# A change to a kernel

A Trainium2 kernel in Tile. Each change is traced through the code before it is run; then its result is given, and at the end why.

## The inputs

From the reference program:

~~~python
D_MODEL = 1024
BATCH = 1
SEQ = 1024
DEPTH = 1
GRID_W = 64
CTX_LEN = 256
NORM_EPS = 1e-6
RW_HEADS = 4
RW_HD = 64
RW_W = RW_HEADS * RW_HD
RW_DECAY_RANK = 64
RW_ICLR_RANK = 64
RW_GATE_RANK = 128
RW_GN_EPS = 64e-5
RW_SPLITS = [RW_W, 2 * RW_W, 3 * RW_W, 3 * RW_W + RW_DECAY_RANK, 3 * RW_W + RW_DECAY_RANK + RW_ICLR_RANK]
RW_COLS = 3 * RW_W + RW_DECAY_RANK + RW_ICLR_RANK + RW_GATE_RANK
SSM_HEADS = 8
SSM_HD = 64
SSM_W = SSM_HEADS * SSM_HD
SSM_GROUPS = 2
SSM_STATE = 64
SSM_CHUNK = 128
SSM_CONV = 3
SSM_CONV_CH = SSM_W + 2 * SSM_GROUPS * SSM_STATE
SSM_COLS = SSM_W + SSM_CONV_CH + SSM_HEADS
GLA_HEADS = 4
GLA_DK = 32
GLA_DV = 64
GLA_KW = GLA_HEADS * GLA_DK
GLA_VW = GLA_HEADS * GLA_DV
GLA_GATE_RANK = 16
GLA_TAU = 16.0
GLA_CHUNK = 64
GLA_COLS = 2 * GLA_KW + GLA_VW + GLA_GATE_RANK + GLA_VW
IN_COLS = RW_COLS + SSM_COLS + GLA_COLS
MIX_W = RW_W + SSM_W + GLA_VW
N_GROUPS = 4
EXPERTS_PER_GROUP = 4
N_EXPERTS = N_GROUPS * EXPERTS_PER_GROUP
TOP_K = 2
~~~

The reference program's inputs, by name, type and shape:

~~~text
x: float32 [1, 1024, 1024]
c: float32 [1, 1024]
ctx: float32 [1, 256, 1024]
c_ctx: float32 [1024]
ada_w: float32 [1, 1024, 6144]
ada_b: float32 [1, 6144]
norm1_g: float32 [1, 1024]
norm2_g: float32 [1, 1024]
w_in: float32 [1, 1024, 3096]
w_out: float32 [1, 1024, 1024]
rw_mu_prev: float32 [1, 1024]
rw_mu_next: float32 [1, 1024]
rw_w0: float32 [1, 2, 256]
rw_w2: float32 [1, 2, 64, 256]
rw_a0: float32 [1, 2, 256]
rw_a2: float32 [1, 2, 64, 256]
rw_g2: float32 [1, 128, 256]
rw_k_k: float32 [1, 256]
rw_k_a: float32 [1, 256]
rw_r_k: float32 [1, 256]
rw_gn_g: float32 [1, 256]
rw_gn_b: float32 [1, 256]
ssm_conv_w: float32 [1, 3, 3, 768]
ssm_conv_b: float32 [1, 768]
ssm_dt_bias: float32 [1, 2, 8]
ssm_a_log: float32 [1, 2, 8]
ssm_d: float32 [1, 8]
ssm_norm_g: float32 [1, 512]
gla_ga2: float32 [1, 2, 16, 128]
gla_gb: float32 [1, 2, 128]
gla_norm_g: float32 [1, 256]
moe_rg_w: float32 [1, 1024, 4]
moe_rg_b: float32 [1, 4]
moe_re_w: float32 [1, 1024, 16]
moe_re_b: float32 [1, 16]
moe_w1: float32 [1, 16, 1024, 512]
moe_w3: float32 [1, 16, 1024, 512]
moe_w2: float32 [1, 16, 512, 1024]
final_g: float32 [1024]
~~~

## The kernel

This version passes the check below. Parts that the changes do not touch are left out, as marked.

~~~python
import math
from contextlib import ExitStack
import concourse.bass as bass
import concourse.tile as tile
from concourse import mybir
from concourse._compat import with_exitstack
import concourse._compat as _compat
def _quiet(msg, *args, **kwargs):
    pass
_compat.warn_once_per_call_stack = _quiet
_compat.log.warn_once_per_call_stack = _quiet
F = mybir.dt.float32
FR = mybir.dt.float32r
I32 = mybir.dt.int32
U32 = mybir.dt.uint32
AF = mybir.ActivationFunctionType
OP = mybir.AluOpType
AX = mybir.AxisListType
PSUM = bass.MemoryType.PSUM
DRAM = bass.MemoryType.DRAM
D = 1024
NK = 8
TC = 256
TL = 1024
TT = TC + TL
EPS = 1e-6
KAPPA = math.exp(-0.5)
def dap(src, off, ap):
    return bass.AP(tensor=src.tensor, offset=src.offset + off, ap=ap)
def ranges(lat_only):
    r = [] if lat_only else [(0, 256)]
    return r + [(256, 768), (768, 1280)]
class Net:
    pass
def sigma(eng, out, t):
    eng.tensor_scalar(out, t, 0.5, 0.5, op0=OP.mult, op1=OP.add)
def consts(g):
    nc, P = g.nc, g.pers
    g.ident = P.tile([128, 128], F, name="ident")
    jp = P.tile([128, 128], F, name="jp")
    nc.gpsimd.iota(jp, pattern=[[1, 128]], base=0, channel_multiplier=-1, allow_small_or_imprecise_dtypes=True)
    nc.vector.tensor_scalar(g.ident, jp, 0.0, None, op0=OP.is_equal)
    g.jp = jp
    g.onesm = P.tile([128, 128], F, name="onesm")
    nc.vector.memset(g.onesm, 1.0)
    g.blk64 = P.tile([128, 128], F, name="blk64")
# ... lines 47 to 49 left out
    g.epsc = P.tile([128, 4], F, name="epsc")
# ... lines 51 to 54 left out
def params(g):
    nc, P, a = g.nc, g.pers, g.a
    rows = g.st.tile([128, 128], F, name="prow")
    rows2 = g.st.tile([128, 128], F, name="prow2")
    nc.vector.memset(rows, 0.0)
    nc.vector.memset(rows2, 0.0)
    g.col = {}
    at = [0, 0]
    def add(k, name, src, n):
        t = (rows, rows2)[k]
        g.col[name] = (k, at[k])
        nc.gpsimd.dma_start(t[at[k]:at[k] + n, :], dap(src, 0, [[128, n], [1, 128]]))
        at[k] += n
    add(0, "n1", a["norm1_g"], 8)
    add(0, "n2", a["norm2_g"], 8)
    add(0, "adab", a["ada_b"], 48)
    add(0, "mup", a["rw_mu_prev"], 8)
    add(0, "mun", a["rw_mu_next"], 8)
    add(0, "w0", a["rw_w0"], 4)
    add(0, "a0", a["rw_a0"], 4)
    add(0, "kk", a["rw_k_k"], 2)
    add(0, "ka", a["rw_k_a"], 2)
    add(0, "rk", a["rw_r_k"], 2)
    add(0, "gng", a["rw_gn_g"], 2)
    add(0, "gnb", a["rw_gn_b"], 2)
    add(0, "gb", a["gla_gb"], 2)
    add(0, "glan", a["gla_norm_g"], 2)
    add(0, "ssmn", a["ssm_norm_g"], 4)
    add(1, "cw", a["ssm_conv_w"], 54)
    add(1, "cb", a["ssm_conv_b"], 6)
    g.pc = P.tile([128, 2, 128], F, name="pc")
    ps = g.ps.tile([128, 512], F, tag="tp", name="pst")
    nc.tensor.transpose(ps[:, 0:128], rows, g.ident)
    nc.tensor.transpose(ps[:, 128:256], rows2, g.ident)
    nc.vector.tensor_copy(g.pc.rearrange("p a b -> p (a b)"), ps[:, 0:256])
    def col(name, j=0, n=1):
        k, o = g.col[name]
        return g.pc[:, k, o + j:o + j + n]
    g.c = col
    g.hb = P.tile([128, 8], F, name="hb")
    k, o = g.col["w0"]
    nc.vector.tensor_scalar(g.hb, g.pc[:, 0, o:o + 8], 0.5, None, op0=OP.mult)
    nc.vector.tensor_scalar(g.pc[:, 1, 0:60], g.pc[:, 1, 0:60], 0.5, None, op0=OP.mult)
    g.mu0 = P.tile([128, 8], F, name="mu0")
    nc.vector.scalar_tensor_tensor(g.mu0, col("mup", 0, 8), -1.0, col("mun", 0, 8), op0=OP.mult, op1=OP.subtract)
    nc.vector.tensor_scalar_add(g.mu0, g.mu0, 1.0)
def conditions(g):
    nc, P, a = g.nc, g.pers, g.a
    rows = g.st.tile([16, 128], F, name="crow")
    for j, n in enumerate(("c", "c_ctx")):
        nc.sync.dma_start(rows[8 * j:8 * j + 8, :], dap(a[n], 0, [[128, 8], [1, 128]]))
    ps = g.ps.tile([128, 512], F, tag="tp", name="pcd")
    nc.tensor.transpose(ps[:, 0:16], rows, g.ident[0:16, 0:16])
    cr = ps[:, 0:16].rearrange("p (j k) -> p k j", j=2)
    g.sg = sg = P.tile([128, 8, 2], F, name="csig")
    nc.scalar.activation(sg, cr, AF.Tanh, scale=0.5)
    sigma(nc.vector, sg, sg)
    nc.vector.tensor_mul(sg, sg, cr)
    g.cond = P.tile([128, 8, 2, 2], FR, name="cond")
    hi, lo = g.cond[:, :, 0, :], g.cond[:, :, 1, :]
    nc.vector.tensor_copy(hi, sg)
    nc.vector.tensor_sub(lo, sg, hi.bitcast(F))
    g.mods = P.tile([128, 48, 2], F, name="mods")
def ada_first(g, gr):
    nc = g.nc
    ps = g.ps.tile([128, 512], F, tag="gm", name="psa1")
    for k in range(8):
        if k % 4 == 0:
            w = g.st.tile([128, 4, 512], F, tag="aw", name="aw", bufs=3)
            nc.sync.dma_start(w, dap(g.a["ada_w"], 128 * 6144 * k + 512 * gr, [[6144, 128], [128 * 6144, 4], [1, 512]]))
        nc.tensor.matmul(ps[0:2, :], g.sg[:, k, :], w[:, k % 4, :], start=k == 0, stop=k == 7)
    row = g.st.tile([2, 512], F, name="arow", tag="arow", bufs=2)
    nc.vector.tensor_copy(row, ps[0:2, :])
    return row
def ada_first_mods(g, gr, row):
    nc = g.nc
    pt = g.ps.tile([128, 4, 2], F, tag="tp", name="psat1")
    for j in range(4):
        nc.tensor.transpose(pt[:, j], row[:, 128 * j:128 * j + 128], g.ident[0:2, 0:2])
    nc.vector.tensor_add(g.mods[:, 4 * gr:4 * gr + 4, :], pt,
                         g.c("adab", 4 * gr, 4)[:, :, None].to_broadcast([128, 4, 2]))
def ada(g, grs):
    nc = g.nc
    for gr in grs:
        ps = g.ps.tile([128, 512], F, tag="mm", name="psa")
        for j in range(4):
            c0 = 512 * gr + 128 * j
            hi, lo = load_split(g, [(c0, c0 + 128)], src=g.a["ada_w"], ncol=6144)
            o = ps[0:4, 128 * j:128 * j + 128]
            for k in range(8):
                cond = g.cond[:, k].rearrange("p q c -> p (q c)")
                nc.tensor.matmul(o, cond, hi[:, k, :], start=k == 0, stop=False)
                nc.tensor.matmul(o, cond, lo[:, k, :], start=False, stop=k == 7)
        pt = g.ps.tile([128, 4, 2, 2], F, tag="mm", name="psat")
        for j in range(4):
            row = g.wst.tile([4, 128], F, name="modrow", tag="modrow", bufs=2)
            nc.vector.tensor_copy(row, ps[0:4, 128 * j:128 * j + 128])
            nc.tensor.transpose(pt[:, j].rearrange("p q c -> p (q c)"), row, g.ident[0:4, 0:4])
        m = g.mods[:, 4 * gr:4 * gr + 4, :]
        nc.vector.tensor_add(m, pt[:, :, 0, :], g.c("adab", 4 * gr, 4)[:, :, None].to_broadcast([128, 4, 2]))
        nc.vector.tensor_add(m, m, pt[:, :, 1, :])
def rows_x(g, tls):
    nc = g.nc
    for tl in tls:
        src, r0 = (g.a["ctx"], tl * 128) if tl < 2 else (g.a["x"], (tl - 2) * 128)
        x = g.st.tile([128, D], F, tag="xt", name="xt", bufs=3)
        nc.sync.dma_start(x, dap(src, r0 * D, [[D, 128], [1, D]]))
        rs = g.st.tile([128, 1], F, tag="rs", name="rs", bufs=4)
        sq = g.st.tile([128, D], F, tag="rsq", name="rsq", bufs=1)
        nc.scalar.activation(sq, x, AF.Square, accum_out=rs)
        nc.scalar.activation(rs, rs, AF.Sqrt, scale=1.0 / D, bias=g.epsc[:, 0:1])
        nc.vector.reciprocal(rs, rs)
        nc.vector.tensor_scalar(x, x, rs, None, op0=OP.mult)
        for hf in range(2):
            pt = g.ps.tile([128, 4, 128], F, tag="mm", name="pth")
            for j in range(4):
                nc.tensor.transpose(pt[:, j, :], x[:, (4 * hf + j) * 128:(4 * hf + j + 1) * 128], g.ident)
            dst = g.xT[:, 4 * hf:4 * hf + 4, tl * 128:(tl + 1) * 128]
            if hf:
                nc.scalar.activation(dst, pt, AF.Copy)
            else:
                nc.vector.tensor_copy(dst, pt)
def norm1(g, ks):
    nc, P = g.nc, g.pers
    n, k0 = len(ks), ks[0]
    gs = P.tile([128, n, 2], F, name=f"gs1{k0}")
    nc.vector.scalar_tensor_tensor(gs, g.mods[:, 8 + k0:8 + k0 + n, :], 1.0,
                                   g.c("n1", k0, n)[:, :, None].to_broadcast([128, n, 2]), op0=OP.add, op1=OP.mult)
    for k in ks:
        for t, st in ((slice(0, TC), 1), (slice(TC, TT), 0)):
            x, hi = g.xT[:, k, t], g.hhi[:, k, t]
            s, b = gs[:, k - k0, st:st + 1], g.mods[:, k, st:st + 1]
            nc.scalar.activation(hi, x, AF.Identity, scale=s, bias=b)
            nc.vector.tensor_scalar(x, x, s, b, op0=OP.mult, op1=OP.add)
            (nc.gpsimd if k % 3 == 2 else nc.vector).tensor_sub(g.hlo[:, k, t], x, hi.bitcast(F))
def load_split(g, cols, src=None, ncol=3096, into=None):
    nc = g.nc
    src = g.a["w_in"] if src is None else src
    n = sum(b - a for a, b in cols)
    raw = g.wst.tile([128, 8, 128], F, tag="wraw", name="wraw", bufs=2)[:, :, 0:n]
    if into is None:
        hi = g.wst.tile([128, 8, 128], FR, tag="whi", name="whi", bufs=2)[:, :, 0:n]
        lo = g.wst.tile([128, 8, 128], FR, tag="wlo", name="wlo", bufs=2)[:, :, 0:n]
    else:
        hi, lo = into
    o = 0
    for a, b in cols:
        nc.sync.dma_start(raw[:, :, o:o + b - a], dap(src, a, [[ncol, 128], [128 * ncol, 8], [1, b - a]]))
        o += b - a
    nc.scalar.activation(hi, raw, AF.Copy)
    g.nsplit = getattr(g, "nsplit", 0) + 1
    (nc.gpsimd if g.nsplit % 2 else nc.vector).tensor_sub(lo, raw, hi.bitcast(F))
    return hi, lo
def mm3(nc, ps, whi, wlo, xhi, xlo):
    for k in range(8):
        nc.tensor.matmul(ps, whi(k), xhi(k), start=k == 0, stop=False)
        nc.tensor.matmul(ps, whi(k), xlo(k), start=False, stop=False)
        nc.tensor.matmul(ps, wlo(k), xhi(k), start=False, stop=k == 7)
def proj_ct(g, cols, lat_only, evac):
    hi, lo = load_split(g, cols)
    n = sum(b - a for a, b in cols)
    for t0, t1 in ranges(lat_only):
        ps = g.ps.tile([128, 512], F, tag="mm", name="psi")
        mm3(g.nc, ps[0:n, 0:t1 - t0], lambda k: hi[:, k, :], lambda k: lo[:, k, :],
            lambda k: g.hhi[:, k, t0:t1], lambda k: g.hlo[:, k, t0:t1])
        evac(ps, t0, t1)
def rw_proj(g, j):
    nc = g.nc
    lat_only = j in (0, 1, 7)
    u = g.tmp.tile([128, 1284], F, tag="u", name="u", bufs=1)
    for z in (0, 257, 1282):
        nc.gpsimd.memset(u[:, z:z + 1], 0.0)
    def evac(ps, t0, t1):
        o = 1 if t0 == 0 else 2
        nc.scalar.activation(u[:, t0 + o:t1 + o], ps[:, 0:t1 - t0], AF.Copy)
    proj_ct(g, [(128 * j, 128 * j + 128)], lat_only, evac)
    if j in (0, 1):
        g.rv = g.tmp.tile([128, 2, TT], F, tag="rv", name="rv", bufs=1)
    if j == 2:
        g.k2 = g.tmp.tile([128, 2, TT], F, tag="k2", name="k2", bufs=1)
    if j < 6:
        out = g.k2[:, j % 2] if j in (2, 3) else g.rv[:, j // 4]
    else:
        out = g.tmp.tile([128, TT], F, tag="wa", name="wa", bufs=1)
# ... lines 239 to 249 left out
SEGS = [(0, 256, (0, 0))] + [(256 + 256 * i, 256, (4 + 4 * i, 16 - 4 * i)) for i in range(4)]
HS = [slice(0, 64), slice(64, 128)]
def chunks(t):
    return t.rearrange("p (c t) -> p c t", t=64)
def flip(v, d):
    return v[:, ::-1, ::-1] if d else v
def rw_consts(g):
    nc, P = g.nc, g.pers
    g.wa2 = P.tile([128, 2, 256], F, name="wa2")
    nc.sync.dma_start(g.wa2[0:64], dap(g.a["rw_w2"], 0, [[256, 64], [64 * 256, 2], [1, 256]]))
    nc.sync.dma_start(g.wa2[64:128], dap(g.a["rw_a2"], 0, [[256, 64], [64 * 256, 2], [1, 256]]))
    g.g2 = P.tile([128, 256], F, name="g2")
    nc.sync.dma_start(g.g2, dap(g.a["rw_g2"], 0, [[256, 128], [1, 256]]))
    g.m01 = P.tile([128, 256], F, name="m01")
    nc.gpsimd.memset(g.m01, 1.0)
    nc.gpsimd.memset(chunks(g.m01)[:, :, 0:1], 0.0)
    g.mG = P.tile([128, 128], F, name="mG")
    for p0, c0, thr, op in ((0, 0, 0.0, OP.is_gt), (64, 0, -64.0, OP.is_gt), (0, 64, 64.0, OP.is_ge),
                            (64, 64, 0.0, OP.is_ge)):
        nc.vector.tensor_scalar(g.mG[p0:p0 + 64, c0:c0 + 64], g.jp[p0:p0 + 64, c0:c0 + 64], thr, None, op0=op)
    g.PC = P.tile([128, 4, 20], F, name="PC")
    g.PCx = P.tile([128, 20, 4, 2], F, name="PCx")
    nc.gpsimd.memset(g.PCx, 0.0)
    g.xD = g.dram.tile([128, 20, 512], F, name="xD")
    g.bktD = g.dram.tile([128, 20, 512], F, name="bktD")
    g.mrD = g.dram.tile([128, 20, 512], F, name="mrD")
    g.rD = g.dram.tile([128, 20, 256], F, name="rD")
    g.mabD = g.dram.tile([2, 128, 20, 128], F, name="mabD")
    g.sD = g.dram.tile([2, 128, 20, 128], F, name="sD")
    g.vtD = g.dram.tile([20, 64, 512], F, name="vtD")
    g.bvD = g.dram.tile([2, 128, TL], F, name="bvD")
    g.gtD = g.dram.tile([2, 128, TL], F, name="gtD")
    z = P.tile([32, 32], F, name="z32")
    nc.gpsimd.memset(z, 0.0)
    for b in range(2):
        for h in range(2):
            nc.sync.dma_start(g.sD[b, 64 * h + 32:64 * h + 64].rearrange("s p (d t) -> s (p d) t", d=2)[:, :, 0:32],
                              z[:, None, :].to_broadcast([32, 40, 32]))
def rw_norm(g, b, k):
    nc = g.nc
    kk = g.tmp.tile([128, TT], F, tag="kk", name="kk", bufs=1)
    nc.vector.tensor_scalar(kk, k, g.c("kk", b), None, op0=OP.mult)
    sqs = []
    for (t0, t1), tag in zip(ranges(False), ("AR", "AR", "BK")):
        n = t1 - t0
        sq = g.tmp.tile([128, 512], F, tag=tag, name="sqn", bufs=2)[:, 0:n]
        nc.scalar.activation(sq, kk[:, t0:t1], AF.Square)
        ps = g.ps.tile([128, 512], F, tag="tp", name="pskk")
# ... lines 298 to 302 left out
def rw_seg(g, b, s, r, k, v, wa, kk):
    nc = g.nc
    t0, n, pos = SEGS[s]
    T = lambda tag, bufs=2, w=256: g.tmp.tile([128, w], F, tag=tag, name=tag, bufs=bufs)
# ... lines 307 to 309 left out
    for d in range(2):
# ... lines 311 to 317 left out
        pt = g.ps.tile([128, 4, 128], F, tag="tp", name="ptv")
# ... lines 319 to 323 left out
        ps = g.ps.tile([128, 2, 256], F, tag="tp", name="psl")
# ... lines 325 to 360 left out
        G = T("G", 2, 1024).rearrange("p (c h t) -> p c h t", h=2, t=128)[:, 0:nch]
        for h in range(2):
            for c0 in range(0, nch, 4):
                pg = g.ps.tile([128, 4, 128], F, tag="gm", name="psg")
# ... lines 365 to 377 left out
        for c0 in range(0, nch, 4):
            pt = g.ps.tile([128, 4, 128], F, tag="gm", name="ptb")
# ... lines 380 to 383 left out
def rw_bonus(g, b, r, k, v):
    nc = g.nc
    for t0 in (0, 256, 512, 768):
        tt = slice(TC + t0, TC + t0 + 256)
        rk = g.tmp.tile([128, 256], F, tag="cum", name="rk", bufs=2)
        nc.vector.scalar_tensor_tensor(rk, r[:, tt], g.c("rk", b), k[:, tt], op0=OP.mult, op1=OP.mult)
        pb = g.ps.tile([128, 512], F, tag="tp", name="pbo")
        nc.tensor.matmul(pb[:, 0:256], g.blk64, rk, start=True, stop=True)
        bv = g.tmp.tile([128, 256], F, tag="cex", name="bv", bufs=2)
        nc.vector.tensor_mul(bv, pb[:, 0:256], v[:, tt])
        nc.sync.dma_start(g.bvD[b, :, t0:t0 + 256], bv)
def rw_gate(g, gl):
    nc = g.nc
    for b in range(2):
        for t0 in (0, 256, 512, 768):
            pg = g.ps.tile([128, 512], F, tag="tp", name="pgt")
            nc.tensor.matmul(pg[:, 0:256], g.g2[:, 128 * b:128 * b + 128], gl[:, TC + t0:TC + t0 + 256], start=True, stop=True)
            gt = g.tmp.tile([128, 256], F, tag="cum", name="gt", bufs=2)
            nc.scalar.activation(gt, pg[:, 0:256], AF.Copy)
            nc.sync.dma_start(g.gtD[b, :, t0:t0 + 256], gt)
def rw_inverse(g, bs, p0, p1):
    nc, W = g.nc, g.tmp
    U = 2 * (p1 - p0)
    NU = U * len(bs)
    n = 4 * NU
    m = n // 2
    Dm = W.tile([128, 32, 32], F, tag="Dm", name="Dm", bufs=1)
# ... lines 411 to 414 left out
    at = lambda w, h, i: (w * 2 + h) * NU + i * U
# ... lines 416 to 420 left out
    tmp = W.tile([128, 256], F, tag="sq", name="Dt", bufs=2)
# ... lines 422 to 427 left out
    DT = W.tile([128, 32, 32], F, tag="t2", name="DT", bufs=1)
    nc.vector.tensor_copy(DT[0:m], Dm[0:m].rearrange("p s t -> p t s"))
    dtD = g.dram.tile([m, 32, 32], F, tag="dtD", name="dtD", bufs=2)
    s2D = g.dram.tile([m, 32, 32], F, tag="s2D", name="s2D", bufs=2)
# ... lines 432 to 438 left out
    t1 = W.tile([128, 32, 32], F, tag="t1", name="t1", bufs=1)[:, 0:NU]
    t2 = W.tile([128, 32, 32], F, tag="t2", name="t2", bufs=1)[:, 0:NU]
# ... lines 441 to 446 left out
    for i0 in range(0, NU, 16):
        px = g.ps.tile([128, 16, 32], F, tag="gm", name="px")
        p2 = g.ps.tile([128, 16, 32], F, tag="gm", name="px2")
# ... lines 450 to 460 left out
def rw_step(g, p):
    nc = g.nc
    T = g.rw
    cd = T.tile([128, 2048], F, tag="cd", name="cd", bufs=2)
    X = cd[:, 0:512].rearrange("p (q h t) -> p q h t", q=4, h=2)
    BKT = cd[:, 512:1024].rearrange("p (q t) -> p q t", q=4)
    S = cd[:, 1024:1280].rearrange("p (b d t) -> p b d t", b=2, d=2)
    nc.sync.dma_start(cd[:, 0:512], g.xD[:, p])
    nc.sync.dma_start(S.rearrange("p b d t -> p b (d t)"), g.sD[:, :, p].rearrange("b s t -> s b t"))
    uv = T.tile([128, 4, 2, 64], F, tag="uv", name="uv", bufs=3)
    Z = T.tile([128, 4, 2, 64], F, tag="Z", name="Z", bufs=3)
    for h in range(2):
        o = HS[1 - h]
        src = g.vtD[p].rearrange("t (q h c) -> t q h c", q=4, h=2)[:, :, h, :]
# ... lines 475 to 480 left out
    if p < 19:
        nc.sync.dma_start(cd[:, 512:1024], g.bktD[:, p])
        g.Zd = T.tile([128, 4, 2, 64], F, tag="Zd", name="Zd", bufs=1)
        nc.gpsimd.tensor_mul(g.Zd, Z, g.PCx[:, p, :, :, None].to_broadcast([128, 4, 2, 64]))
    pa = g.ps.tile([128, 4, 64], F, tag="ch", name="pa")
# ... lines 486 to 488 left out
    rh = T.tile([128, 4, 64], F, tag="rh", name="rh", bufs=2)
    nc.vector.tensor_copy(rh, pa)
    pb = g.ps.tile([128, 4, 64], F, tag="ch", name="pb")
# ... lines 492 to 496 left out
    if p < 19:
        g.pz = g.ps.tile([128, 4, 64], F, tag="ch", name="pz")
# ... lines 499 to 503 left out
    MR = cd[:, 1280:1792].rearrange("p (q h t) -> p q h t", q=4, h=2)
    R = cd[:, 1792:2048].rearrange("p (q t) -> p q t", q=4)
    nc.sync.dma_start(cd[:, 1280:1792], g.mrD[:, p])
    nc.sync.dma_start(cd[:, 1792:2048], g.rD[:, p])
    py = g.ps.tile([128, 2, 2, 64], F, tag="rg", name="py")
# ... lines 509 to 515 left out
    if p == 4:
        g.y = T.tile([128, 2, TL], F, tag="y", name="y")
# ... lines 518 to 523 left out
def rw_finish(g):
    nc = g.nc
    T = lambda: g.rw.tile([128, 2048], F, tag="cd", name="fw", bufs=2).rearrange("p (i t) -> p i t", i=2)
    for b in range(2):
# ... lines 528 to 531 left out
        for t0 in (0, 512):
            ts = slice(t0, t0 + 512)
            pm = g.ps.tile([128, 512], F, tag="ch", name="pm")
# ... lines 535 to 538 left out
        for t0 in (0, 512):
            pv = g.ps.tile([128, 512], F, tag="ch", name="pv")
# ... lines 541 to 552 left out
def plain_proj(g, name, c0, lat_only, silu):
    nc = g.nc
    d = g.sp[name] = g.dram.tile([128, TT], F, tag="sp_" + name, name="sp_" + name)
    def evac(ps, t0, t1):
        n = t1 - t0
        o = g.tmp.tile([128, 512], F, tag="o2", name="po", bufs=2)[:, 0:n]
        nc.scalar.activation(o, ps[:, 0:n], AF.Copy, scale=0.5 if silu else 1.0)
        if silu:
            half_silu(g, o, n)
        nc.sync.dma_start(d[:, t0:t1], o)
    proj_ct(g, [(c0, c0 + 128)], lat_only, evac)
def half_silu(g, o, n):
    t = g.tmp.tile([128, 512], F, tag="o3", name="th", bufs=2)[:, 0:n]
    g.nc.scalar.activation(t, o, AF.Tanh)
    g.nc.vector.scalar_tensor_tensor(o, t, 1.0, o, op0=OP.add, op1=OP.mult)
def z_proj(g, j):
    plain_proj(g, f"z{j}", 1024 + 128 * j if j < 4 else 2840 + 128 * (j - 4), True, True)
def qk_proj(g, j):
    plain_proj(g, "qk"[j], 2312 + 128 * j, j == 0, False)
def conv_proj(g, j):
    nc = g.nc
    lat_only = j == 5
    gr = g.tmp.tile([128, 1284], F, tag="u", name="gr", bufs=1)[:, 0:1188].rearrange("p (r c) -> p r c", c=66)
    gc = g.tmp.tile([128, 258], F, tag="gc", name="gc", bufs=1)
    for e in (gr[:, 0, :], gr[:, 17, :], gr[:, :, 0], gr[:, :, 65], gc[:, 0:1], gc[:, 257:258]):
        nc.gpsimd.memset(e, 0.0)
    def evac(ps, t0, t1):
        if t0 == 0:
            nc.scalar.activation(gc[:, 1:257], ps[:, 0:256], AF.Copy)
        else:
            r = 1 + (t0 - TC) // 64
            nc.scalar.activation(gr[:, r:r + 8, 1:65], ps.rearrange("p (r c) -> p r c", c=64), AF.Copy)
    proj_ct(g, [(1536 + 128 * j, 1664 + 128 * j)], lat_only, evac)
    d = g.sp[f"x{j}"] = g.dram.tile([128, TT], F, tag=f"sp_x{j}", name=f"sp_x{j}")
    w = lambda tap: g.c("cw", 6 * tap + j)
    def conv(t0, t1, src, taps):
        out = g.tmp.tile([128, 512], F, tag="o2", name="co", bufs=2)[:, 0:t1 - t0]
        o = out.rearrange("p (r c) -> p r c", c=64) if t0 else out
        nc.scalar.activation(o, src(1, 1), AF.Identity, scale=w(4), bias=g.c("cb", j))
        for dy, dx in taps:
            nc.vector.scalar_tensor_tensor(o, src(dy, dx), w(3 * dy + dx), o, op0=OP.mult, op1=OP.add)
        half_silu(g, out, t1 - t0)
        nc.sync.dma_start(d[:, t0:t1], out)
# ... lines 596 to 600 left out
def tc_proj(g):
    nc = g.nc
    g.vgD = g.dram.tile([10, 128, 280], F, name="vgD")
    hi = g.tmp.tile([128, 8, 280], FR, tag="rv", name="thi", bufs=1)
    lo = g.tmp.tile([128, 8, 280], FR, tag="k2", name="tlo", bufs=1)
    o = 0
    for a, b in ((2568, 2696), (2696, 2824), (2824, 2840), (2304, 2312)):
        load_split(g, [(a, b)], into=(hi[:, :, o:o + b - a], lo[:, :, o:o + b - a]))
        o += b - a
    for tl in range(10):
        ts = slice(128 * tl, 128 * tl + 128)
        ps = g.ps.tile([128, 512], F, tag="mm", name="pst")
        mm3(nc, ps[:, 0:280], lambda k: g.hhi[:, k, ts], lambda k: g.hlo[:, k, ts], lambda k: hi[:, k, :],
            lambda k: lo[:, k, :])
        v = g.tmp.tile([128, 280], F, tag="o2", name="vgo", bufs=2)
        nc.vector.tensor_copy(v, ps[:, 0:280])
        nc.sync.dma_start(g.vgD[tl], v)
def gla_consts(g):
    nc, P = g.nc, g.pers
    g.ga2 = P.tile([16, 2, 128], F, name="ga2")
    nc.sync.dma_start(g.ga2, dap(g.a["gla_ga2"], 0, [[128, 16], [16 * 128, 2], [1, 128]]))
    g.mA = P.tile([128, 2, 64], I32, name="mA")
    f = g.st.tile([128, 2, 64], F, name="mAf")
    for i in range(2):
        o = slice(64 * i, 64 * i + 64)
        nc.vector.tensor_scalar(f[o, 0], g.jp[o, 64 * i:64 * i + 64], 0.0, None, op0=OP.is_ge)
        nc.vector.tensor_scalar(f[o, 1], g.jp[o, 64 * i:64 * i + 64], 0.0, None, op0=OP.is_le)
    nc.vector.tensor_copy(g.mA, f)
def gla_states(g):
    nc = g.nc
    W = g.gl
    glT = W.tile([16, TT], F, name="glT")
    for tl in range(10):
        pt = g.ps.tile([128, 512], F, tag="gl", name="ptg")
        nc.tensor.transpose(pt[0:16, 0:128], g.vg[:, tl, 256:272], g.ident)
        nc.scalar.activation(glT[:, 128 * tl:128 * tl + 128], pt[0:16, 0:128], AF.Copy)
    T = lambda tag, bufs=1: W.tile([128, 512], F, tag=tag, name=tag, bufs=bufs)
    g.gq = [W.tile([128, 3, TL], F, name=f"gq{d}") for d in range(2)]
    g.gS = W.tile([128, 2, 20, 64], F, name="gS")
    sc = 32 ** -0.5
    la = W.tile([128, 2, TT], F, tag="la", name="la")
    for d in range(2):
        for t0, t1 in ranges(False):
            ps = g.ps.tile([128, 512], F, tag="gl", name="pgz")
# ... lines 645 to 652 left out
    for d in range(2):
# ... lines 654 to 657 left out
        for t0, t1 in ranges(False)[:1] + ranges(True)[::1 - 2 * d]:
# ... lines 659 to 667 left out
            tot = W.tile([128, 8], F, tag="tot", name="tot", bufs=2)
# ... lines 669 to 684 left out
            for tl in tls:
                pt = g.ps.tile([128, 512], F, tag="gl", name="ptk")
                nc.tensor.transpose(pt[:, 0:128], ke[:, 128 * tl - t0:128 * tl - t0 + 128], g.ident)
                kt = W.tile([128, 128], F, tag="ke", name="ke", bufs=2)
                nc.scalar.activation(kt, pt[:, 0:128], AF.Copy)
                for i in (0, 1)[::1 - 2 * d]:
# ... lines 691 to 694 left out
                    pk = g.ps.tile([128, 64], F, tag="gl", name="pkv")
# ... lines 696 to 700 left out
def gla_out(g):
    nc = g.nc
    W = g.gl
    for gr in range(2):
        att = W.tile([128, 2 * TT], F, tag="la", name="att", bufs=1)
        asum = att[:, 0:1024].rearrange("p (h j t) -> p h j t", h=4, j=4)
        for h in range(4):
            hs = slice(32 * h, 32 * h + 32)
            ps = g.ps.tile([128, 2, 4, 64], F, tag="gl", name="pat")
# ... lines 710 to 721 left out
        for hp in range(2):
            oT = W.tile([128, 512], F, tag="oT", name="oT", bufs=2)
            for i in range(2):
                po = g.ps.tile([128, 4, 64], F, tag="gl", name="po")
# ... lines 726 to 739 left out
        for hp in range(2):
            sq = W.tile([128, 512], F, tag=("mn", "cum")[hp], name="gsq", bufs=1)
            nc.scalar.activation(sq, oTs[hp], AF.Square)
            pn = g.ps.tile([128, 512], F, tag="gl", name="pn")
# ... lines 744 to 747 left out
        for hp in range(2):
            sq, oT = sqs[hp][0], oTs[hp]
            rr = W.tile([128, 512], F, tag=("q", "k")[hp], name="rr", bufs=1)
# ... lines 751 to 755 left out
def ssd_consts(g):
    nc, P = g.nc, g.pers
    g.dskip = P.tile([128, 4], F, name="dskip")
    for h in range(2):
        nc.sync.dma_start(g.dskip[HS[h]], dap(g.a["ssm_d"], h, [[0, 64], [2, 4]]))
    bc = P.tile([128, 2, 16], F, name="ssbc")
# ... lines 762 to 764 left out
    g.nea = P.tile([128, 2, 8], F, name="nea")
    nc.scalar.activation(g.nea.rearrange("p d h -> p (d h)"), bc[:, 1], AF.Exp)
    nc.vector.tensor_scalar(g.nea, g.nea, -1.0, None, op0=OP.mult)
    g.mT = P.tile([128, 4, 128], F, name="mT")
    for i, op in enumerate((OP.is_ge, OP.is_le, OP.is_lt, OP.is_gt)):
        nc.vector.tensor_scalar(g.mT[:, i, :], g.jp, 0.0, None, op0=op)
def ssd_dt(g):
    nc, W = g.nc, g.sd
    n = 160
    T = lambda name: W.tile([128, 2, 10, 8], F, tag=name, name=name)
# ... lines 775 to 786 left out
    m = W.tile([128, 160], I32, tag="srs", name="dm")
# ... lines 788 to 797 left out
    for d in range(2):
        ps = g.ps.tile([128, 4, 128], F, tag="sd", name="psd")
# ... lines 800 to 806 left out
    g.dec = W.tile([128, 2, 10, 4], F, tag="dec", name="dec")
    for h in range(2):
        nc.vector.tensor_copy(g.dec[HS[h]], tot[HS[h], :, :, 4 * h:4 * h + 4])
    g.mL = W.tile([128, 2, 8, 128], F, tag="mL", name="mL")
# ... lines 811 to 813 left out
def ssd_states(g):
    nc, W = g.nc, g.sd
    g.xr = g.dram.tile([10, 128, 512], F, tag="sxr", name="sxr")
    g.st = W.tile([128, 2, 8, 256], F, tag="st", name="st")
    sc = W.tile([128, 2, 2, 256], F, tag="E", name="sc", bufs=1)
    for tl in range(10):
        ts = slice(128 * tl, 128 * tl + 128)
        xt = W.tile([128, 5, 128], F, tag="xt2", name="xt", bufs=2)
        for j in range(5):
            nc.sync.dma_start(xt[:, j, :], g.sp[f"x{j}"][:, ts])
        pt = g.ps.tile([128, 4, 128], F, tag="sd", name="ptx")
        for j in range(4):
            nc.tensor.transpose(pt[:, j, :], xt[:, j, :], g.ident)
        x = W.tile([128, 8, 64], F, tag="x", name="x", bufs=2)
# ... lines 828 to 830 left out
        pb = g.ps.tile([128, 512], F, tag="sd", name="ptB")
        nc.tensor.transpose(pb[:, 0:128], xt[:, 4, :], g.ident)
        B = W.tile([128, 128], F, tag="B", name="B", bufs=2)
        nc.vector.tensor_copy(B, pb[:, 0:128])
        ps = g.ps.tile([128, 2, 256], F, tag="sd", name="pss")
        for d in range(2):
            xs = W.tile([128, 8, 64], F, tag=f"A{d}", name="xs", bufs=1)
# ... lines 838 to 842 left out
    for d in range(2):
        order = list(range(10)) if d == 0 else [1, 0] + list(range(9, 1, -1))
        acc = None
        for i, tl in enumerate(order):
            own = sc[:, d, tl, :] if tl < 2 else g.st[:, d, tl - 2, :]
            if i == 0:
                acc = W.tile([128, 256], F, tag="sacc", name="sacc", bufs=3)
                nc.gpsimd.tensor_copy(acc, own)
                continue
            if i < 9:
                nxt = W.tile([128, 256], F, tag="sacc", name="sacc", bufs=3)
# ... lines 854 to 859 left out
def ssd_out(g):
    nc, W = g.nc, g.sd
    for tl in range(2, 10):
        ts = slice(128 * tl, 128 * tl + 128)
        xt = W.tile([128, 6, 128], F, tag="xt2", name="xt2", bufs=2)
        for j in range(6):
            nc.sync.dma_start(xt[:, j, :], g.sp[f"x{j}"][:, ts])
        zt = W.tile([128, 4, 128], F, tag="zt", name="zt", bufs=1)
        for j in range(4):
            nc.sync.dma_start(zt[:, j, :], g.sp[f"z{j}"][:, ts])
        x = W.tile([128, 8, 64], F, tag="x", name="x2", bufs=2)
        nc.sync.dma_start(x.rearrange("p h c -> p (h c)"), g.xr[tl])
        A = [W.tile([128, 8, 128], F, tag=f"A{d}", name=f"A{d}", bufs=1) for d in range(2)]
# ... lines 873 to 875 left out
        E = W.tile([128, 8, 128], F, tag="E", name="E", bufs=1)
        for q in range(2):
            pe = g.ps.tile([128, 4, 128], F, tag="sd", name="pe")
# ... lines 879 to 885 left out
        pc = [g.ps.tile([128, 128], F, tag="sd", name="pcb") for gr in range(2)]
        po = [g.ps.tile([128, 2, 4, 64], F, tag="sd", name="pyo") for gr in range(2)]
        yo = W.tile([128, 8, 64], F, tag="yo", name="yo", bufs=1)
        for gr in range(2):
# ... lines 890 to 895 left out
            t2 = W.tile([128, 2, 4, 64], F, tag="t2", name="t2", bufs=1)
# ... lines 897 to 900 left out
        if tl in (2, 6):
            yzs = W.tile([128, 4, 512], F, tag="yz", name="yz", bufs=1)
            sqs = W.tile([128, 512], F, tag="sqs", name="sqs", bufs=1)
        tk = slice(128 * ((tl - 2) % 4), 128 * ((tl - 2) % 4) + 128)
        yz = yzs[:, :, tk]
        for j in range(4):
            py = g.ps.tile([128, 128], F, tag="sd", name="pyd")
# ... lines 908 to 913 left out
        sq = W.tile([128, 4, 128], F, tag="ssq", name="ssq", bufs=1)
# ... lines 915 to 919 left out
        pn = g.ps.tile([128, 512], F, tag="sd", name="pnn")
# ... lines 921 to 926 left out
def outproj_consts(g):
    nc, W = g.nc, g.op
    P = g.pers
    g.xnt = W.tile([128, D], F, name="xn")
    g.woh = W.tile([128, 8, D], FR, name="woh")
    g.wol = W.tile([128, 8, D], FR, name="wol")
    G = W.tile([128, D], F, tag="ox", name="grow", bufs=2)
    for hf in range(2):
        pg = g.ps.tile([128, 4, 128], F, tag="ch", name="pgr")
        for j in range(4):
            dg = W.tile([128, 128], F, tag="dg", name="dg", bufs=2)
# ... lines 938 to 940 left out
    for k in range(8):
        w = W.tile([128, D], F, tag="wraw", name="wraw", bufs=2)
# ... lines 943 to 946 left out
    g.gs2 = P.tile([128, 8], F, name="gs2")
    nc.vector.scalar_tensor_tensor(g.gs2, g.mods[:, 32:40, 0], 1.0, g.c("n2", 0, 8), op0=OP.add, op1=OP.mult)
    g.rwt = rw = W.tile([128, 8, 20], F, name="rw")
    nc.sync.dma_start(rw[:, :, 0:4], dap(g.a["moe_rg_w"], 0, [[4, 128], [512, 8], [1, 4]]))
    nc.sync.dma_start(rw[:, :, 4:20], dap(g.a["moe_re_w"], 0, [[16, 128], [2048, 8], [1, 16]]))
    g.rb = rb = W.tile([128, 20], F, name="rb")
    nc.sync.dma_start(rb[:, 0:4], dap(g.a["moe_rg_b"], 0, [[0, 128], [1, 4]]))
    nc.sync.dma_start(rb[:, 4:20], dap(g.a["moe_re_b"], 0, [[0, 128], [1, 16]]))
    pr = g.ps.tile([128, 512], F, tag="ch", name="prb")
    for k in range(8):
        sh = W.tile([128, 128], F, tag="dg", name="shb", bufs=2)
# ... lines 958 to 962 left out
def outproj(g):
    nc, W, P, rw, rb = g.nc, g.op, g.pers, g.rwt, g.rb
    g.lgt = P.tile([128, 8, 20], F, name="lgt")
    g.x1d = g.dram.tile([8, 128, D], F, tag="x1d", name="x1d")
    g.xnD = g.dram.tile([TL, D], F, name="xnD")
    for tl in range(8):
        ts = slice(128 * tl, 128 * tl + 128)
        x = W.tile([128, D], F, tag="ox", name="ox", bufs=2)
        nc.sync.dma_start(x, dap(g.a["x"], tl * 128 * D, [[D, 128], [1, D]]))
        mx = W.tile([128, 8, 128], F, tag="mx", name="mx", bufs=2)
        nc.sync.dma_start(mx, g.mixD[:, :, ts].rearrange("j p t -> p j t"))
        mh = W.tile([128, 8, 128], FR, tag="mh", name="mh", bufs=2)
        ml = W.tile([128, 8, 128], FR, tag="ml", name="ml", bufs=2)
        nc.scalar.activation(mh, mx, AF.Copy)
        nc.vector.tensor_sub(ml, mx, mh.bitcast(F))
        xt = W.tile([128, 8, 128], F, tag="oxt", name="oxt", bufs=1)
        for hf in range(2):
            ps = g.ps.tile([128, 512], F, tag="ch", name="pso")
# ... lines 981 to 983 left out
            pt = g.ps.tile([128, 4, 128], F, tag="sd", name="pto")
# ... lines 985 to 989 left out
        rs = W.tile([128, 1], F, tag="ors", name="ors", bufs=2)
# ... lines 991 to 995 left out
        pl = g.ps.tile([128, 128], F, tag="rg", name="pl")
        for k in range(8):
            nc.tensor.matmul(pl[0:20, :], rw[:, k, :], xt[:, k, :], start=k == 0, stop=k == 7)
        lt = W.tile([20, 128], F, tag="olt", name="olt", bufs=2)
        nc.vector.tensor_copy(lt, pl[0:20, :])
        pt = g.ps.tile([128, 512], F, tag="sd", name="ptl")
        nc.tensor.transpose(pt[:, 0:20], lt, g.ident[0:20, 0:20])
        nc.vector.scalar_tensor_tensor(g.lgt[:, tl, :], pt[:, 0:20], rs, rb, op0=OP.mult, op1=OP.add)
CAPS = [192, 160, 152, 148, 148, 144, 144, 144, 144, 140, 136, 116, 112, 100, 96, 96]
GBASE = [0]
for _i in range(0, 16, 4):
    GBASE.append(-(-(GBASE[-1] + sum(CAPS[_i:_i + 4])) // 128) * 128)
BASE = [GBASE[_i // 4] + sum(CAPS[_i // 4 * 4:_i]) for _i in range(16)]
OVF = GBASE[4]
NB = OVF // 128
NT = NB + 32
BF = mybir.dt.bfloat16
def route(g):
    nc, W, P = g.nc, g.rt, g.pers
    V = nc.vector
    T = lambda name, *sh, dt=F: W.tile([128] + list(sh), dt, tag=name, name=name)
    ps = lambda name: g.ps.tile([128, 512], F, tag="mm", name=name)
    it = g.it128
    gl, el = g.lgt[:, :, 0:4], g.lgt[:, :, 4:20]
    def first_max(x, n, name):
        m, i, oh = T(name + "m", 8), T(name + "i", 8), T(name + "o", 8, n)
        itn = it[:, None, 0:n].to_broadcast([128, 8, n])
        V.tensor_reduce(m, x, axis=AX.X, op=OP.max)
        V.tensor_tensor(out=oh, in0=x, in1=m[:, :, None].to_broadcast([128, 8, n]), op=OP.is_lt)
        V.scalar_tensor_tensor(oh, oh, 64.0, itn, op0=OP.mult, op1=OP.add)
        V.tensor_reduce(i, oh, axis=AX.X, op=OP.min)
        V.tensor_tensor(out=oh, in0=itn, in1=i[:, :, None].to_broadcast([128, 8, n]), op=OP.is_equal)
        return m, i, oh
    gm, gi, goh = first_max(gl, 4, "g")
# ... lines 1030 to 1041 left out
    M = T("M", 8, 16, dt=BF)
# ... lines 1043 to 1072 left out
    pt = ps("pt")
    nc.tensor.matmul(pt[:, 0:16], g.onesm[0:16, :], rk[0:16], start=True, stop=True)
    g.tab = P.tile([1, 16], I32, name="tabi")
# ... lines 1076 to 1099 left out
    A = T("A", 16, 128, dt=BF)
    V.tensor_tensor(out=A, in0=it[:, None, :].to_broadcast([128, 16, 128]),
                    in1=slf[:, :, None].to_broadcast([128, 16, 128]), op=OP.is_equal)
    def blocks(b0, n):
        Bf = T(f"Bf{b0}", 16, n, dt=BF)
        B = T(f"B{b0}", 16, 2, n, dt=BF)
        V.tensor_tensor(out=Bf, in0=it[:, None, b0:b0 + n].to_broadcast([128, 16, n]),
                        in1=shf[:, :, None].to_broadcast([128, 16, n]), op=OP.is_equal)
        for q in range(2):
            V.tensor_mul(B[:, :, q, :], Bf, g.idp[:, q, :, None].to_broadcast([128, 16, n]))
        return B
# ... lines 1111 to 1117 left out
    g.toki = P.tile([128, NB], I32, name="toki")
    V.tensor_scalar(g.toki, rw, 1.0, None, op0=OP.subtract)
    V.tensor_scalar(g.toki, g.toki, 1023, None, op0=OP.bitwise_and)
    g.rowD = g.dram.tile([NT, 128], I32, name="rowD")
# ... lines 1122 to 1138 left out
    g.ovt = P.tile([1, 33], I32, name="ovt")
# ... lines 1140 to 1146 left out
    g.wt = P.tile([128, 8, 2], F, name="wt")
# ... lines 1148 to 1154 left out
def route_consts(g):
    nc, P = g.nc, g.pers
    g.it128 = P.tile([128, 128], F, name="it128")
    nc.gpsimd.iota(g.it128, pattern=[[1, 128]], base=0, channel_multiplier=0, allow_small_or_imprecise_dtypes=True)
    g.ip = P.tile([128, 1], F, name="ip")
    nc.gpsimd.iota(g.ip, pattern=[[0, 1]], base=0, channel_multiplier=1, allow_small_or_imprecise_dtypes=True)
    g.dump = P.tile([128, 128], F, name="dump")
    nc.gpsimd.iota(g.dump, pattern=[[1, 128]], base=2049, channel_multiplier=0, allow_small_or_imprecise_dtypes=True)
    r, h = g.st.tile([128, 2, 8], I32, name="idr"), g.st.tile([128, 2, 16], I32, name="idh")
# ... lines 1164 to 1166 left out
    g.idp = P.tile([128, 2, 16], F, name="idp")
    nc.vector.tensor_copy(g.idp, h)
    g.oneb, g.mb = P.tile([128, 128], BF, name="oneb"), P.tile([128, 128], BF, name="mb")
    nc.vector.memset(g.oneb, 1.0)
    nc.vector.tensor_copy(g.mb, g.mT[:, 3, :])
    cb = g.st.tile([16, 2, 16], F, name="capf")
# ... lines 1173 to 1176 left out
    g.capc = P.tile([16, 2], F, name="capc")
    nc.vector.tensor_reduce(g.capc, cb, axis=AX.X, op=OP.add)
def gather(g, hT, c0, m, idx):
    nc, W = g.nc, g.ex
    xr = W.tile([128, D], F, tag="xr", name="xr", bufs=3)
    nc.gpsimd.indirect_dma_start(out=xr[0:m, :], out_offset=None, in_=g.xnD,
                                 in_offset=bass.IndirectOffsetOnAxis(ap=idx[0:m], axis=0))
    for hf in range(2):
        pt = g.ps.tile([128, 4, 128], F, tag="tp", name="pte")
# ... lines 1186 to 1195 left out
def expert(g, e, hT, s0, n, idx, X):
    nc, W = g.nc, g.ex
    w1, w3 = (X.tile([128, 8, 512], F, tag=x, name=x) for x in ("w1", "w3"))
    w2 = g.ex1.tile([128, 4, D], F, tag="w2", name="w2", bufs=2)
    for w, src in ((w1, "moe_w1"), (w3, "moe_w3")):
        nc.sync.dma_start(w, g.a[src][0, bass.ds(e, 1)].rearrange("o (k p) f -> p (o k) f", p=128))
    nc.sync.dma_start(w2, g.a["moe_w2"][0, bass.ds(e, 1)].rearrange("o (k p) f -> p (o k) f", p=128))
    hid = W.tile([128, 4, 192], F, tag="hid", name="hid", bufs=2)
    for f in range(4):
        fs = slice(128 * f, 128 * f + 128)
        p1 = g.ps.tile([128, 192], F, tag="mm", name="p1")
        p3 = g.ps.tile([128, 192], F, tag="mm", name="p3")
# ... lines 1208 to 1212 left out
    yT = W.tile([128, 8, 192], F, tag="yT", name="yT", bufs=2)
    for k in range(8):
        p = g.ps.tile([128, 192], F, tag="mm", name="p2")
# ... lines 1216 to 1219 left out
    for c0 in range(0, n, 128):
        m = min(128, n - c0)
        yr = W.tile([128, D], F, tag="yr", name="yr", bufs=2)
        for hf in range(2):
            pt = g.ps.tile([128, 4, 128], F, tag="tp", name="pty")
# ... lines 1225 to 1230 left out
def moe(g, gr):
    nc = g.nc
    SP = mybir.EngineType.SP
    hT = g.ex.tile([128, 8, 656], F, tag="hT", name="hT", bufs=2)
    b0 = GBASE[gr]
    used = sum(CAPS[4 * gr:4 * gr + 4])
    for c0 in range(0, used, 128):
        i = (b0 + c0) // 128
        gather(g, hT, c0, min(128, used - c0), g.toki[:, i:i + 1])
    for r in range(4 * gr, 4 * gr + 4):
        e = nc.values_load(g.tab[0:1, r:r + 1], engines=[SP], min_val=0, max_val=15)
        def idx():
            t = g.ex.tile([128, 2], I32, tag="idx", name="idx", bufs=3)
            nc.sync.dma_start(t, dap(g.rowD, BASE[r], [[1, 128], [128, 2]]))
            return t
        expert(g, e, hT, BASE[r] - b0, CAPS[r], idx, (g.ex, g.ex1)[r % 2])
def moe_rest(g):
    nc, tc = g.nc, g.tc
    E = mybir.EngineType
    n = nc.values_load(g.ovt[0:1, 32:33], min_val=0, max_val=32)
    with tc.For_i(0, n, 1) as j:
        e = nc.values_load(g.ovt[0:1, bass.ds(j, 1)], engines=[E.SP], min_val=0, max_val=15)
        ix = g.ex.tile([128, 2], I32, tag="ovi", name="ovi", bufs=1)
        nc.sync.dma_start(ix[:, 0:1], g.rowD[bass.ds(j + NB, 1)].rearrange("o p -> p o"))
        nc.vector.tensor_scalar(ix[:, 1:2], ix[:, 0:1], 1023, None, op0=OP.bitwise_and)
        hT = g.ex.tile([128, 8, 656], F, tag="hT", name="hTo", bufs=2)
        gather(g, hT, 0, 128, ix[:, 1:2])
        expert(g, e, hT, 0, 128, lambda: ix, g.ex1)
def final_loads(g):
    nc = g.nc
    g.fg = g.ex.tile([128, D], F, tag="xr", name="fg", bufs=3)
    nc.sync.dma_start(g.fg, dap(g.a["final_g"], 0, [[0, 128], [1, D]]))
    g.x1 = []
    for h, tag in enumerate(("w1", "w3")):
        t = g.ex.tile([128, 4, D], F, tag=tag, name="x1")
        nc.sync.dma_start(t, g.x1d[4 * h:4 * h + 4].rearrange("t p c -> p t c"))
        g.x1 += [t[:, i] for i in range(4)]
def final(g):
    nc = g.nc
    for tl in range(8):
        x = g.x1[tl]
        if tl % 2 == 0:
            if tl % 4 < 2:
                yy = g.ex.tile([128, 2, 2, D], F, tag="hT", name="yy", bufs=2)
            else:
                yy = g.ex1.tile([128, 2, 2, D], F, tag="w2", name="yy", bufs=2)
# ... lines 1277 to 1281 left out
        rs = g.ex.tile([128, 1], F, tag="frs", name="frs", bufs=2)
# ... lines 1283 to 1285 left out
        nc.vector.scalar_tensor_tensor(o, x, rs, g.fg, op0=OP.mult, op1=OP.mult)
        nc.scalar.dma_start(dap(g.out, tl * 128 * D, [[D, 128], [1, D]]), o)
_INS = ["x", "c", "ctx", "c_ctx", "ada_w", "ada_b", "norm1_g", "norm2_g", "w_in", "w_out", "rw_mu_prev", "rw_mu_next",
        "rw_w0", "rw_w2", "rw_a0", "rw_a2", "rw_g2", "rw_k_k", "rw_k_a", "rw_r_k", "rw_gn_g", "rw_gn_b", "ssm_conv_w",
# ... lines 1290 to 1292 left out
def block_kernel(ctx, tc, a, out, dbg=None):
# ... lines 1294 to 1297 left out
    pool = lambda name, **k: tc.tile_pool(name=name, bufs=1, **k)
# ... lines 1299 to 1301 left out
    class Banks:
        def __init__(self, **banks):
            self.banks = banks
        def __enter__(self):
            self.cm = pool("ps", space=PSUM)
            self.pool = self.cm.__enter__()
            g.ps = self
        def __exit__(self, *e):
            return self.cm.__exit__(*e)
        def tile(self, shape, dt, tag, name):
            return self.pool.tile(shape, dt, tag=tag, name=name, bufs=self.banks[tag])
    g.mixD = g.dram.tile([8, 128, TL], F, name="mixD")
    with Banks(mm=4, tp=2, gm=2):
        consts(g)
        with pool("hp") as g.hp, pool("wst") as g.wst:
            g.hhi = g.hp.tile([128, 8, TT], FR, name="hhi")
            g.hlo = g.hp.tile([128, 8, TT], FR, name="hlo")
            with pool("st") as g.st:
                conditions(g)
                g.xT = g.st.tile([128, 8, TT], F, name="xT")
                rows = {}
                for i, gr in enumerate((0, 2, 1, 3)):
                    rows_x(g, range(3 * i, min(10, 3 * i + 3)))
                    rows[gr] = ada_first(g, gr)
                    if i == 0:
                        params(g)
                    if i:
                        ada_first_mods(g, gr, rows[gr])
                    if i == 1:
                        ada_first_mods(g, 0, rows[0])
# ... lines 1332 to 1337 left out
            with pool("tmp") as g.tmp:
                wa = rw_proj(g, 6)
                rest = [(z_proj, j) for j in range(6)] + [(qk_proj, j) for j in range(2)]
                conv = [(conv_proj, j) for j in range(6)]
                mods = list(range(4, 12))
                def fill(jobs, n):
                    for f, j in jobs[:n]:
                        f(g, j)
                        if mods and g.nsplit % 2:
                            ada(g, [mods.pop(0)])
                    del jobs[:n]
                for b in range(2):
# ... lines 1350 to 1359 left out
                tc_proj(g)
                ada(g, mods)
    with Banks(ch=2, rg=1, sd=3, gl=2):
        with pool("gl") as g.gl:
            g.vg = g.gl.tile([128, 10, 280], F, name="vg")
# ... lines 1365 to 1377 left out
    g.yD = g.dram.tile([2048 + 128, D], F, name="yD")
    with Banks(mm=5, tp=3):
        with pool("ex") as g.ex:
            with pool("rt") as g.rt:
# ... lines 1382 to 1388 left out
def kernel(**inputs):
# ... lines 1390 to 1392 left out
    from concourse.bass_utils import run_bass_kernel_spmd as _run
    nc = _bacc.Bacc("TRN2", target_bir_lowering=False, num_devices=1)
    arrays, args = {}, {}
    for name in _INS:
        a = _np.ascontiguousarray(inputs[name])
        arrays[f"in_{name}_dram"] = a
        args[name] = nc.dram_tensor(f"in_{name}_dram", a.shape, mybir.dt.from_np(a.dtype), kind="ExternalInput").ap()
    out = nc.dram_tensor("out_0_dram", (1, TL, D), F, kind="ExternalOutput").ap()
# ... lines 1401 to 1405 left out
~~~

## The check

Each version is built for the chip and then run in the instruction-level simulator with its race detector on. The run must end, and the outputs must be finite and agree with the reference within bounds. A version can fail by a data race, a semaphore race, a deadlock, NaN or inf, wrong values, a read of memory that it has not written, or a refusal by the build. The simulator fills memory that was never written with NaN and refuses most reads of bytes that still belong to an earlier tile. Tile gives a tile its slot at its first write; tiles of one tag take their slots in the order in which the code first writes them, while other ready work may be reordered; a deadlock over slots is found when the kernel is built.

## Change 1, to the kernel above

~~~diff
--- before.py
+++ after.py
@@ -110,10 +110,6 @@
     nc.scalar.activation(sg, cr, AF.Tanh, scale=0.5)
     sigma(nc.vector, sg, sg)
     nc.vector.tensor_mul(sg, sg, cr)
-    g.cond = P.tile([128, 8, 2, 2], FR, name="cond")
-    hi, lo = g.cond[:, :, 0, :], g.cond[:, :, 1, :]
-    nc.vector.tensor_copy(hi, sg)
-    nc.vector.tensor_sub(lo, sg, hi.bitcast(F))
     g.mods = P.tile([128, 48, 2], F, name="mods")
 def ada_first(g, gr):
     nc = g.nc
@@ -123,12 +119,12 @@
             w = g.st.tile([128, 4, 512], F, tag="aw", name="aw", bufs=3)
             nc.sync.dma_start(w, dap(g.a["ada_w"], 128 * 6144 * k + 512 * gr, [[6144, 128], [128 * 6144, 4], [1, 512]]))
         nc.tensor.matmul(ps[0:2, :], g.sg[:, k, :], w[:, k % 4, :], start=k == 0, stop=k == 7)
-    row = g.st.tile([2, 512], F, name="arow", tag="arow", bufs=2)
+    row = g.st.tile([2, 512], F, name="arow", tag="arow", bufs=1)
     nc.vector.tensor_copy(row, ps[0:2, :])
     return row
-def ada_first_mods(g, gr, row):
-    nc = g.nc
-    pt = g.ps.tile([128, 4, 2], F, tag="tp", name="psat1")
+def ada_mods(g, gr, row, tag):
+    nc = g.nc
+    pt = g.ps.tile([128, 4, 2], F, tag=tag, name="psat")
     for j in range(4):
         nc.tensor.transpose(pt[:, j], row[:, 128 * j:128 * j + 128], g.ident[0:2, 0:2])
     nc.vector.tensor_add(g.mods[:, 4 * gr:4 * gr + 4, :], pt,
@@ -138,21 +134,13 @@
     for gr in grs:
         ps = g.ps.tile([128, 512], F, tag="mm", name="psa")
         for j in range(4):
-            c0 = 512 * gr + 128 * j
-            hi, lo = load_split(g, [(c0, c0 + 128)], src=g.a["ada_w"], ncol=6144)
-            o = ps[0:4, 128 * j:128 * j + 128]
+            w = g.wst.tile([128, 8, 128], F, tag="wraw", name="wada", bufs=2)
+            nc.sync.dma_start(w, dap(g.a["ada_w"], 512 * gr + 128 * j, [[6144, 128], [128 * 6144, 8], [1, 128]]))
             for k in range(8):
-                cond = g.cond[:, k].rearrange("p q c -> p (q c)")
-                nc.tensor.matmul(o, cond, hi[:, k, :], start=k == 0, stop=False)
-                nc.tensor.matmul(o, cond, lo[:, k, :], start=False, stop=k == 7)
-        pt = g.ps.tile([128, 4, 2, 2], F, tag="mm", name="psat")
-        for j in range(4):
-            row = g.wst.tile([4, 128], F, name="modrow", tag="modrow", bufs=2)
-            nc.vector.tensor_copy(row, ps[0:4, 128 * j:128 * j + 128])
-            nc.tensor.transpose(pt[:, j].rearrange("p q c -> p (q c)"), row, g.ident[0:4, 0:4])
-        m = g.mods[:, 4 * gr:4 * gr + 4, :]
-        nc.vector.tensor_add(m, pt[:, :, 0, :], g.c("adab", 4 * gr, 4)[:, :, None].to_broadcast([128, 4, 2]))
-        nc.vector.tensor_add(m, m, pt[:, :, 1, :])
+                nc.tensor.matmul(ps[0:2, 128 * j:128 * j + 128], g.sg[:, k, :], w[:, k, :], start=k == 0, stop=k == 7)
+        row = g.wst.tile([2, 512], F, tag="arow", name="arow", bufs=1)
+        nc.vector.tensor_copy(row, ps[0:2, :])
+        ada_mods(g, gr, row, "mm")
 def rows_x(g, tls):
     nc = g.nc
     for tl in tls:
@@ -1326,9 +1314,9 @@
                     if i == 0:
                         params(g)
                     if i:
-                        ada_first_mods(g, gr, rows[gr])
+                        ada_mods(g, gr, rows[gr], "tp")
                     if i == 1:
-                        ada_first_mods(g, 0, rows[0])
+                        ada_mods(g, 0, rows[0], "tp")
                 for k in (0, 4):
                     norm1(g, range(k, k + 4))
                 rw_consts(g)
~~~

### Trace

1. The diff, hunk by hunk.
 - `conditions`: `g.cond` (pers, FR, 128 B per partition) and its hi/lo writes go; `g.sg` stays.
 - `ada_first`: `row`, tag "arow" in pool st, [2, 512], goes from `bufs=2` to `bufs=1`.
 - `ada_first_mods` becomes `ada_mods(g, gr, row, tag)`; its PSUM tile `psat` takes its tag from the caller.
 - `ada`: the `load_split` call and the FR pairs are replaced by an fp32 load into tag "wraw" of wst and fp32 matmuls into `ps[0:2, ...]`; one `row` in wst, tag "arow", `bufs=1`; then `ada_mods(..., "mm")`.
 - `block_kernel`: two call sites renamed, both with "tp". Their order is unchanged.

2. Removed `g.cond`. The printed readers of `g.cond` outside `conditions` were the matmuls in the old `ada`, which are gone too. `g.sg` is written by the Tanh activation, `sigma` and `tensor_mul` before any `ada_first`, so the new reads in `ada` have a writer under the same name. No printed line still names `g.cond`; left-out lines cannot be checked.

3. New operands in `ada`. `g.sg[:, k, :]` is [128, 2] fp32 in SBUF, `w[:, k, :]` is [128, 128] fp32 in SBUF, and the output is `ps[0:2, 128*j:128*j+128]` in PSUM. That is lhsT.T @ rhs with K=128, M=2, N=128, legal in shape and memory. `ada_first` already multiplies the same stationary operand by fp32 weights.

 Could `start` for j=1 destroy j=0? By the PSUM page of the Trainium skill, the first matmul of a group clears written-bits over the whole 2 KiB bank on the quadrants it writes, but not data. The j=0 group ends at k=7 before j=1 starts, with matmuls completing in program order, and j=0 gets no further accumulation. The columns 0..127 keep their sums. This closes.

4. Load indexing in `ada`. The offset is `512*gr + 128*j` with `[[6144,128],[128*6144,8],[1,128]]`: row 128k+p, column 512gr+128j+c. For gr=4, j=0 it starts at column 2048; for gr=11, j=3 it ends at 5632+384+127 = 6143, the last column. `w` is fully written before the matmuls. The tag "wraw" has the same [128, 8, 128] F shape as in `load_split` and two slots; each `w` is last read by its own j's matmuls, before the next such tile in code. No hold crosses a later allocation.

5. `ada`'s own "arow" in wst, one slot. For a group the row is written, then read by four transposes inside `ada_mods`, all before the next `ada` writes another row. `ps` (mm) is read by `tensor_copy` before `psat` (mm) is filled; with mm=4 both fit. No cycle here.

6. Side effect of dropping `load_split`: `g.nsplit` no longer advances by 4 per group. `fill` tests `g.nsplit % 2`; adding 4 never altered parity, so the test gives the same answers. The final `ada(g, mods)` takes what remains.

7. Space. In wst, the old "modrow" was two [4, 128] tiles of 512 B; the new row is 2048 B, growth of at most about 1 KiB there. pers loses 128 B and st loses one 2 KiB row. Growth is small and the total cannot be formed from the printed lines.

8. The "arow" tag in st, now with a single slot. The driving loop is `for i, gr in enumerate((0, 2, 1, 3))`.
 - i=0, gr=0: `rows[0] = ada_first(g, 0)`. `nc.vector.tensor_copy(row, ps[0:2, :])` is the first write and takes the only slot. `params(g)` follows. `if i:` is false, so row 0 is not yet read.
 - i=1, gr=2: `rows[2] = ada_first(g, 2)`. Its `tensor_copy` is row 2's first write and needs the slot held by row 0.
 - Then `ada_mods(g, 2, rows[2], "tp")`, and only after that, under `if i == 1:`, `ada_mods(g, 0, rows[0], "tp")`, row 0's only reader.

 Before the change, two slots let rows 0 and 2 live together. The question is whether the scheduler may simply hoist row 0's transposes ahead of the copy into row 2.

9. Testing that hoist. Row 0's reader is `nc.tensor.transpose(pt[:, j], row[:, ...], ...)`, whose j=0 instance is the first write of a `psat` tile of tag "tp". The code's order of first writes in "tp" is: `pst` in `params` (i=0), `psat` for gr=2, `psat` for gr=0. Tiles of one tag are first written in code order, so `psat` for gr=0 cannot be first written before `psat` for gr=2.
 - `psat`(2)'s first write reads row 2, so it waits for row 2's `tensor_copy`.
 - Row 2's `tensor_copy` waits for the "arow" slot.
 - That slot is released after row 0's four transposes.
 - Those begin with `psat`(0)'s first write, which stands behind `psat`(2)'s first write.

 The chain returns to its beginning. The two "tp" slots do not help, because order within the tag is what blocks, not slot count. The hoist is therefore not available, and the cycle exists on every schedule.

10. Later trips, for completeness. At i=2, gr=1 and i=3, gr=3 each row is written and then consumed at once by `ada_mods`, so one slot would suffice. Only the deferral of gr=0 past gr=2, needed because `params(g)` comes after the first `ada_first`, keeps two rows live.

11. Weighing. The new fp32 arithmetic, indices, tags in wst and parity all close, and no earlier refusal is visible. The one-slot "arow" in st forms a closed wait between row 0, row 2 and the two `psat` tiles that does not depend on timing. The forecast is a deadlock over slots, found when the kernel is built.

Verdict before the run: it deadlocks (chance of passing: 4 in 100).

### Result

The version deadlocked.

~~~text
DeadlockException: Deadlock detected!
Tile wraw_1635 (needed by I-1638, InstDMACopy from kernel.py::190) is waiting for a slot of tag 'wraw' (without tag= or offset=, a tile's tag is its name) of pool 'wst' (bufs=2); all of that tag's slots are held by wraw_775, wraw_841.
Tile arow_281 (needed by I-282, InstTensorCopy from kernel.py::123) is waiting for a slot of tag 'arow' (without tag= or offset=, a tile's tag is its name) of pool 'st' (bufs=1); all of that tag's slots are held by arow_174.
Tile whi_776 (needed by I-779, InstActivation from kernel.py::192) is waiting for a slot of tag 'whi' (without tag= or offset=, a tile's tag is its name) of pool 'wst' (bufs=2); all of that tag's slots are held by whi_585, whi_681.
Tile psa1_396 (needed by I-399, InstMatmult from kernel.py::121) is waiting for a slot of tag 'gm' of pool 'ps' (bufs=2); all of that tag's slots are held by psa1_268, psa1_355.
If the tiles on a line above must be live at the same time, raise bufs= for their tag or give some of them another tag.
  line 1389, in kernel: with _tile.TileContext(nc, schedule_with_timeline_sim=True) as tc:
~~~

## Why change 1 failed

Another version passed the same check. Against the failing version:

~~~diff
--- before.py
+++ after.py
@@ -1307,16 +1307,12 @@
             with pool("st") as g.st:
                 conditions(g)
                 g.xT = g.st.tile([128, 8, TT], F, name="xT")
-                rows = {}
                 for i, gr in enumerate((0, 2, 1, 3)):
                     rows_x(g, range(3 * i, min(10, 3 * i + 3)))
-                    rows[gr] = ada_first(g, gr)
+                    row = ada_first(g, gr)
                     if i == 0:
                         params(g)
-                    if i:
-                        ada_mods(g, gr, rows[gr], "tp")
-                    if i == 1:
-                        ada_mods(g, 0, rows[0], "tp")
+                    ada_mods(g, gr, row, "tp")
                 for k in (0, 4):
                     norm1(g, range(k, k + 4))
                 rw_consts(g)
~~~

The message names the root line: arow_281 needs a slot of tag 'arow' in pool 'st' (`bufs=1`), and arow_174 holds it. By code order these are likely the rows of gr=2 and gr=0.

In trip i=0, `rows[gr] = ada_first(g, gr)` writes row 0, but `if i:` skips its reader. In trip i=1, `ada_first` must write row 2 before `ada_mods(g, 0, rows[0], "tp")` stands in the code. Row 0 gives up its slot only after its transposes. The first of them is the first write of a `psat` tile of tag "tp", behind the gr=2 `psat`, which needs row 2. The deciding rule is the stated one, that tiles of one tag are first written in code order; the message prints no "tp" line, so that link is likely.

psa1_396 likely waits because psa1_268 cannot be copied into arow_281. The 'wraw' and 'whi' lines are likely later victims, since `norm1` needs the mods.

Before the change, `bufs=2` held both rows. The repair replaces the dictionary and the two conditional calls by `row = ada_first(g, gr)` and one `ada_mods(g, gr, row, "tp")` per trip, after `params(g)`. Each row is then consumed before the next is written, so one slot suffices. This cures the cycle.

On a chip. The build stops while the instructions are being ordered, so no program exists and nothing reaches a chip.

The trace in hindsight. The forecast was right, and steps 8 and 9 decided it: two rows live at once on one slot, with the "tp" order barring the hoist. The message confirms the arow wait; the "tp" link is supported by the ordering rule and is not printed.

Step 10 is false in "needed because `params(g)` comes after the first `ada_first`": `params(g)` runs in trip 0 before `if i:`, so gr=0 could be consumed there, as the passing version does. Step 9's list of first writes in "tp" is incomplete: `pcd` in `conditions` comes before `pst`; the order of the two `psat` tiles is not affected.

Space in step 7 recounts correctly: 2048 B against two tiles of 512 B. The passing version keeps the fp32 `ada` of steps 3 to 6 and passed, which settles those doubts for the simulator.

To carry over. When a change lowers a tag's bufs to 1, walk the calling loop for any tile whose reader comes after the next tile of that tag is written, and check whether the reader's own output tag has an order that keeps it from being moved earlier.
